# A change to a kernel

A Trainium2 kernel in Tile. Each change is traced through the code before it is run; then its result is given, and at the end why.

## The inputs

From the reference program:

~~~python
D_MODEL = 1024
BATCH = 1
SEQ = 512
DEPTH = 2
CHUNK = 64
Q_BLOCK = 128
PLE_DIM = 256
MLA_HEADS = 4
MLA_NOPE = 64
MLA_ROPE = 32
MLA_V = 64
MLA_Q_RANK = 192
MLA_KV_RANK = 128
ROPE_THETA = 10000.0
DIFF_HEADS = 4
DIFF_QK = 64
DIFF_V = 2 * DIFF_QK
SB_HEADS = 4
SB_D = 64
REL_BUCKETS = 32
REL_MAX_DIST = 128
N_EXPERTS = 16
N_GROUPS = 4
EXPERTS_PER_GROUP = N_EXPERTS // N_GROUPS
TOP_K = 2
D_EXPERT = 512
MLA_IN = MLA_Q_RANK + MLA_KV_RANK + MLA_ROPE
DIFF_IN = 2 * DIFF_HEADS * 2 * DIFF_QK + DIFF_HEADS * DIFF_V
SB_IN = 3 * SB_HEADS * SB_D
D_IN = MLA_IN + DIFF_IN + SB_IN
D_MIX = MLA_HEADS * MLA_V + DIFF_HEADS * DIFF_V + SB_HEADS * SB_D
DEEPNORM_ALPHA = (2 * DEPTH) ** 0.25
DEEPNORM_BETA = (8 * DEPTH) ** -0.25
EPS = 1e-5
NEG_INF = -1e30
kernel_name = "hybrid_chunk_causal_mla_diff_stickbreak_moe"
~~~

The reference program's inputs, by name, type and shape:

~~~text
x: float32 [1, 512, 1024]
p: float32 [2, 1, 512, 256]
positions: int32 [1, 512]
w_in: float32 [2, 1024, 2656]
mla_q_norm: float32 [2, 192]
mla_w_uq: float32 [2, 192, 384]
mla_kv_norm: float32 [2, 128]
mla_w_ukv: float32 [2, 128, 512]
diff_lambda_q1: float32 [2, 64]
diff_lambda_k1: float32 [2, 64]
diff_lambda_q2: float32 [2, 64]
diff_lambda_k2: float32 [2, 64]
diff_subln: float32 [2, 128]
rel_bias: float32 [32, 4]
w_o: float32 [2, 1024, 1024]
ln1_g: float32 [2, 1024]
ln1_b: float32 [2, 1024]
router_w: float32 [1024, 16]
router_b: float32 [16]
w_gate: float32 [2, 16, 1024, 512]
w_up: float32 [2, 16, 1024, 512]
w_down: float32 [2, 16, 512, 1024]
ple_proj: float32 [2, 256, 1024]
ple_gate: float32 [2, 1024, 1024]
ln2_g: float32 [2, 1024]
ln2_b: float32 [2, 1024]
~~~

## The kernel

This version passes the check below. Parts that the changes do not touch are left out, as marked.

~~~python
import math
from contextlib import ExitStack
from fractions import Fraction
import concourse.bass as bass
import concourse.tile as tile
from concourse import mybir
from concourse._compat import with_exitstack
F32 = mybir.dt.float32
F32R = mybir.dt.float32r
BF = mybir.dt.bfloat16
I32 = mybir.dt.int32
U32 = mybir.dt.uint32
AF = mybir.ActivationFunctionType
OP = mybir.AluOpType
AX = mybir.AxisListType
NEG = -1e30
EPS = 1e-5
L, S, D, NT = 2, 512, 1024, 4
NE, DE = 16, 512
ALPHA = (2 * L) ** 0.25
LINE = 640
CAP = 112
B_AT = (1152, 512, 768, 0)
STEPS = [(None, 15), (-90, 14), (-63, 13), (-45, 12), (-31, 11), (-22, 10), (-15, 9), (-11, 8), (-7, 7), (-6, 6),
         (-5, 5), (-4, 4), (-3, 3), (-2, 2), (-1, 1), (0, 0), (1, 17), (2, 18), (3, 19), (4, 20), (5, 21), (6, 22),
         (7, 23), (8, 24), (12, 25), (16, 26), (23, 27), (32, 28), (46, 29), (64, 30), (91, 31)]
C_ID, C_IOTA = 0, 128
C_COL = 256
# ... lines 29 to 31 left out
C_KEEP = C_T8 + 8
C_STRICT, C_CHUNK, C_TRI = C_KEEP, C_KEEP + 128, C_KEEP + 192
C_ALL = C_TRI + 128
# ... lines 35 to 55 left out
TWO_PI = 2 * Fraction("3.14159265358979323846264338327950288419716939937510582")
def parts(x):
    out = []
    for bits in (9, 21, 48):
        v = Fraction(round(x * 2 ** bits), 2 ** bits)
        out.append(float(v))
        x -= v
    return out
def residue(w):
    x = Fraction(2) ** w
    return x - round(x / TWO_PI) * TWO_PI
@with_exitstack
def tile_kernel(ctx, tc, A, out):
    nc = tc.nc
    V, SC, PE, G = nc.vector, nc.scalar, nc.tensor, nc.gpsimd
    f32 = lambda ap: ap.bitcast(F32)
    one = ctx.enter_context(tc.tile_pool(name="one", bufs=1))
    w2 = ctx.enter_context(tc.tile_pool(name="w2", bufs=5))
    w4 = ctx.enter_context(tc.tile_pool(name="w4", bufs=4))
    sm = ctx.enter_context(tc.tile_pool(name="sm", bufs=4))
    ps = ctx.enter_context(tc.tile_pool(name="ps", bufs=2, space=bass.MemoryType.PSUM))
    dr = ctx.enter_context(tc.tile_pool(name="dr", bufs=1, space=bass.MemoryType.DRAM))
    FLEX = (10, 13)
    MRING = [(4, 6), (14, 15), (5, 7)]
    TEMP = 11
    LAST = 8
    TPOS = 3
    SLOTS = [i for i in range(15) if i not in (*FLEX, TEMP, LAST)]
    RA = one.tile([128, len(SLOTS), 2048], F32R, name="RA")
    NRAW = 3
    RAW = one.tile([128, NRAW, 2048], F32, name="RAW")
    VB = one.tile([128, 4096], F32, name="VB")
    CT = one.tile([128, C_KEEP], F32, name="CT")
    IDB = one.tile([128, 128], BF, name="IDB")
    STB = one.tile([128, 128], BF, name="STB")
    CHB = one.tile([128, 64], BF, name="CHB")
    IOB = one.tile([128, 128], BF, name="IOB")
    TRB = one.tile([128, 128], BF, name="TRB")
    ONB = one.tile([128, 128], BF, name="ONB")
    ONF = one.tile([128, 128], F32, name="ONF")
    MLA_FIRST = (3, 2)
    MLA_REST = "a1 a0 n3 n2 n1 t3 l3 n0 t2 l2 t1 l1 t0 l0"
    LAST_RING = [(14, 12), (5, 7), (0, 2), (1, 3), (4, 6)]
    ON_POOL = (0,)
    HALF = one.tile([128, 8], F32, name="HALF")
    lnp = ctx.enter_context(tc.tile_pool(name="lnp", bufs=1))
    RW = one.tile([128, 8, 32], F32R, name="RW")
    RB = one.tile([128, 16], F32, name="RB")
    ID = CT[:, C_ID:C_ID + 128]
    col = lambda k: CT[:, k:k + 1]
    bias_d = dr.tile([4, 128, 1280], F32, name="bias_d")
    row_d = dr.tile([4, LINE], F32, name="row_d")
    line_d = dr.tile([4, 128, LINE], F32, name="line_d")
    tab_d = dr.tile([3, 16, 512], F32, name="tab_d")
    h1_d = [dr.tile([S, D], F32, name=f"h1_{i}") for i in range(L)]
    h2_d = [dr.tile([S, D], F32, name=f"h2_{i}") for i in range(L)]
    ov_d = [dr.tile([2, 4, NE, 128], I32, name=f"ov_{i}") for i in range(L)]
    over_d = dr.tile([S, D], F32, name="over_d")
    y_d = [dr.tile([S, D], F32, name=f"y_{i}") for i in range(L)]
    def acc(tag="mm"):
        return ps.tile([128, 512], F32, tag=tag, name=tag)
    def trp():
        return ps.tile([128, 4, 128], F32, tag="tr", name="trp")
    def after(later, earlier, wait=mybir.DependencyClass.NoSync):
        for e in earlier:
            tc.add_manual_dep(later.ins, e.ins.name, mybir.DependencyInfo(wait, mybir.DependencyReason.DATA),
                              reason="order")
    def R(slot, off, n, k=None):
        ap = (RA[:, SLOTS.index(slot)] if slot in SLOTS else state[f"slot{slot}"])[:, off:off + n]
        return ap.rearrange("p (k n) -> p k n", k=k) if k else ap
    def bc(src, n):
        return bass.AP(tensor=src.tensor, offset=src.offset, ap=[[0, 128], [1, n]])
    def column(src, n):
        return bass.AP(tensor=src.tensor, offset=src.offset, ap=[[1, n], [1, 1]])
# ... lines 130 to 132 left out
    def take(name, dtype, tag="LN"):
        state[name] = lnp.tile([128, 2048], dtype, name=name, tag=tag)
    state = {"ring": [0, 1, 2], "hold": [], "first": [], "copies": []}
    take("LN", F32)
    def raw_chunk(pieces, n):
        i = state["ring"].pop(0)
        state["ring"].append(i)
        t = (RAW[:, i] if i < NRAW else state[f"raw{i}"])[:, :n]
        for view, src in pieces:
            d = nc.sync.dma_start(view(t), src)
            state["last_load"] = d
            if state["hold"]:
                after(d, state["hold"], mybir.DependencyClass.Sync)
        return t
    def split(src, hi, lo, scale=None):
        if scale is None:
            return [SC.copy(hi, src), V.tensor_sub(lo, src, f32(hi))]
        return [SC.activation(hi, src, AF.Copy, scale=scale),
                V.scalar_tensor_tensor(lo, src, scale, f32(hi), op0=OP.mult, op1=OP.subtract)]
    def convert(raw, pair, n):
        hi, lo = R(pair[0], 0, n), R(pair[1], 0, n)
        for a in range(0, n, 1024):
            b = min(n, a + 1024)
            after(SC.copy(hi[:, a:b], raw[:, a:b]), state["copies"])
            after(V.tensor_sub(lo[:, a:b], raw[:, a:b], f32(hi[:, a:b])), state["first"])
        return hi, lo
    def chunk512(src, pair):
        hi, lo = convert(raw_chunk([(k512, src)], 2048), pair, 2048)
        return k512(hi), k512(lo)
    def mm3(o, sh, sl, mh, ml, start, stop):
        PE.matmul(o, sh, mh, start=start, stop=False)
        PE.matmul(o, sh, ml, start=False, stop=False)
        return PE.matmul(o, sl, mh, start=False, stop=stop)
    HS = (0, 1, 2, 3)
    def hT(part, k):
        return R(HS[2 * part + k // 4], (k % 4) * 512, 512)
    def rows_to_T(row, t, tags=("tr", "tr")):
        subs, his = [], []
        for g in range(2):
            p = acc(tags[g]).rearrange("p (j n) -> p j n", j=4)
            for j in range(4):
                PE.transpose(p[:, j], row[:, tsl(4 * g + j)], ID)
            hi, lo = [R(HS[2 * i + g], 0, 2048, 4)[:, :, tsl(t)] for i in range(2)]
            done = split(p, hi, lo)
            subs.append(done[1])
            his.append(done[0])
        return subs, his
    def base(t, a=0, b=1024):
        return VB[:, t * 1024 + a:t * 1024 + b]
    VD = VB[:, :2048].rearrange("p (t n) -> p t n", t=4)
    VS = VB[:, 2048:3072].rearrange("p (t n) -> p t n", t=4)
    VM = RAW[:, 2, 1024:].rearrange("p (t n) -> p t n", t=4)
    SC.dma_start(CT, A["consts"][:, :C_KEEP])
    masks = w4.tile([128, C_ALL - C_KEEP], F32, name="masks", tag="w4")
# ... lines 187 to 190 left out
    for t in range(NT):
# ... lines 192 to 194 left out
        d = nc.sync.dma_start(place(t), A["x"][0, tsl(t), :])
        after(d, loads[-1:] if t else [])
        loads.append(d)
        if t == 0:
            rows_to_T(place(t), t)
    V.tensor_copy(IDB, ID)
    V.tensor_copy(STB, masks[:, C_STRICT - C_KEEP:C_STRICT - C_KEEP + 128])
    V.tensor_copy(CHB, masks[:, C_CHUNK - C_KEEP:C_CHUNK - C_KEEP + 64])
# ... lines 203 to 207 left out
    W_IN = [A["w_in"][l].rearrange("(k p) c -> p k c", p=128) for l in range(L)]
    def first_chunks(l):
        raw = first_raw if l == 0 else raw_chunk([(k256, W_IN[l][:, :, 2400:2656])], 2048)
        hi, lo = convert(raw, (5, 7), 2048)
        return k256(hi), k256(lo)
    def value_chunks(l):
        return [chunk512(W_IN[l][:, 4 * i:4 * i + 4, 1376:1888], ((4, 6), (5, 7))[i]) for i in range(2)]
    def layer_params(l):
        q = G if l == 0 else nc.sync
        gq = sm.tile([128, 4], F32, name="gq", bufs=1)
        V.memset(gq, 0.0)
# ... lines 219 to 223 left out
        lv = w2.tile([128, 4, 64], F32, name="lv", tag="w2")
# ... lines 225 to 227 left out
        le = sm.tile([128, 2], F32, name="le", bufs=1)
# ... lines 229 to 231 left out
    MAGIC = 1.5 * 2.0 ** 23
    def nearest(o, x, unit):
        V.tensor_scalar(o, x, MAGIC * unit, None, op0=OP.add)
        V.tensor_scalar(o, o, -MAGIC * unit, None, op0=OP.add)
    def axpy(o, x, s, y):
        V.scalar_tensor_tensor(o, x, s, y, op0=OP.mult, op1=OP.add)
    def rotary_tables():
        p64 = w2.tile([128, 64], I32, name="p64", tag="w2")
        G.dma_start(p64, bass.AP(tensor=pos.tensor, offset=pos.offset, ap=[[0, 16], [64, 8], [1, 64]]))
        ag = w4.tile([128, 10, 64], F32, name="ag", tag="w4")
# ... lines 242 to 268 left out
        halfpi = sm.tile([128, 1], F32, name="halfpi", bufs=1)
# ... lines 270 to 277 left out
    def router_weights():
        rwr = w2.tile([128, 8, 16], F32, name="rwr", tag="w2")
        G.dma_start(rwr, A["router_w"].rearrange("(k p) e -> p k e", p=128))
        split(rwr, RW[:, :, :16], RW[:, :, 16:])
        G.dma_start(RB, bc(A["router_b"], 16))
    def bias_lines():
        relb = sm.tile([32, 4], F32, name="relb", bufs=1)
        G.dma_start(relb, A["rel_bias"])
        oneh = w4.tile([32, LINE], F32, name="oneh", tag="w4")
        G.dma_start(oneh, A["onehot"])
        ln = w4.tile([4, LINE], F32, name="ln", tag="w4")
# ... lines 289 to 296 left out
    def position_flag():
        prow = w2.tile([1, 512], I32, name="prow", tag="w2")
        G.dma_start(prow, bass.AP(tensor=pos.tensor, offset=pos.offset, ap=[[512, 1], [1, 512]]))
        it = w2.tile([1, 512], I32, name="it", tag="w2")
        G.iota(it, pattern=[[-1, 512]], base=0, channel_multiplier=0)
        after(V.tensor_tensor(it, it, prow, op=OP.add), state["first"])
        V.tensor_tensor(it, it, prow[:, 0:1].to_broadcast([1, 512]), op=OP.bitwise_xor)
        df = w2.tile([1, 512], F32, name="df", tag="w2")
        V.tensor_scalar(df, it, 0.0, None, op0=OP.not_equal)
        mxd = sm.tile([1, 1], F32, name="mxd", bufs=1)
        V.tensor_reduce(mxd, df, axis=AX.X, op=OP.max)
        flag = sm.tile([1, 1], I32, name="flag", bufs=1)
        V.tensor_copy(flag, mxd)
        return flag
    def relative_bias(flag):
# ... lines 312 to 320 left out
        with cond.Else():
# ... lines 322 to 337 left out
            for qb in range(4):
# ... lines 339 to 342 left out
                for h in range(4):
                    for t, b in STEPS:
                        data = rbc[:, b, h:h + 1].to_broadcast([128, n])
                        if t is None:
                            V.tensor_copy(bt[:, :n], data)
                        else:
                            V.tensor_scalar(rel[:, 1, :n], rel[:, 0, :n], float(t), None, op0=OP.is_ge)
                            V.copy_predicated(bt[:, :n], rel[:, 1, :n].bitcast(U32), data)
                    nc.sync.dma_start(bias_d[h, :, B_AT[qb]:B_AT[qb] + n], bt[:, :n])
    for l in range(L):
# ... lines 353 to 357 left out
        def project_vd():
            vd = value_chunks(l)
            for t in range(NT):
                p = acc()
                for k in range(8):
                    w = vd[k // 4]
                    mm3(p, hT(0, k)[:, tsl(t)], hT(1, k)[:, tsl(t)], w[0][:, k % 4], w[1][:, k % 4], k == 0, k == 7)
                SC.copy(VD[:, t], p)
        def project_vs():
            for t in range(NT):
                p = acc()
                for k in range(8):
                    if l == 0 and k == 4 and t + 1 < NT:
                        state["first"], state["copies"] = rows_to_T(place(t + 1), t + 1)
                    mm3(p[:, :256], hT(0, k)[:, tsl(t)], hT(1, k)[:, tsl(t)], vs[0][:, k], vs[1][:, k], k == 0, k == 7)
                SC.copy(VS[:, t], p[:, :256])
        ring = [(4, 6), (5, 7)]
        def turn(ring=ring):
            ring.append(ring.pop(0))
            return ring[-1]
        def in_chunk(ranges, pair=None):
            n = sum(b - a for a, b in ranges)
            pieces, o = [], 0
            for a, b in ranges:
                pieces.append((lambda t, o=o, m=b - a: t.rearrange("p (k c) -> p k c", k=8)[:, :, o:o + m],
                               W_IN[l][:, :, a:b]))
                o += b - a
            hi, lo = convert(raw_chunk(pieces, 8 * n), pair or turn(), 8 * n)
            return (hi.rearrange("p (k c) -> p k c", k=8), lo.rearrange("p (k c) -> p k c", k=8))
        def proj_T(w, c0):
            p = acc()
            for k in range(8):
                mm3(p, w[0][:, k, c0:c0 + 128], w[1][:, k, c0:c0 + 128], hT(0, k), hT(1, k), k == 0, k == 7)
            return p
        def proj_qk(q0, k0, qslot, kslot, ko, pair=None):
            w = in_chunk([(q0, q0 + 128), (k0, k0 + 128)], pair)
            kl = R(qslot, 1024, 512)
            pq, heads = proj_T(w, 0), []
            for o in range(2):
                rows, others = slice(64 * o, 64 * o + 64), slice(64 - 64 * o, 128 - 64 * o)
                q, k = R(qslot, 512 * o, 512), R(kslot, ko + 512 * o, 512)
                split(pq[rows], q[rows], q[others], 0.125)
                heads.append((q, k, kl, rows, others))
            pk = proj_T(w, 128)
            for q, k, kl, rows, others in heads:
                split(pk[rows], k[rows], kl[rows])
                G.tensor_copy(k[others], f32(k[rows]))
            return heads
        def scores_packed(head, qb):
            q, k, kl, rows, others = head
            s = acc("s")
            n = max(256, 128 * (qb + 1))
            PE.matmul(s[:, :n], q[:, tsl(qb)], k[:, :n], start=True, stop=False)
            PE.matmul(s[:, :n], q[rows, tsl(qb)], kl[rows, :n], start=False, stop=False)
            return s
        def scores(qh, ql, kh, kl, qb, rows):
            s = acc("s")
            n = max(256, 128 * (qb + 1))
            mm3(s[:, :n], qh[:rows, tsl(qb)], ql[:rows, tsl(qb)], kh[:rows, :n], kl[:rows, :n], True, False)
            return s
        def to_PT(P, n, eng):
            p = trp()
            for kb in range(n // 128):
                PE.transpose(p[:, kb], P[:, tsl(kb)], ID)
            pt = w2.tile([128, 512], F32, name="pt", tag="w2")
            src = p.rearrange("p a b -> p (a b)")[:, :n]
            (SC.copy if eng is SC else V.tensor_copy)(pt[:, :n], src)
            return pt
        MIX = [[R(s, o + 512 * i, 512) for i in range(2)]
               for s, o in ((14, 0), (14, 1024), (11, 0), (11, 1024), (9, 0), (9, 1024), (8, 0), (8, 1024))]
        sig, exps = [], []
        def attend_sb(j, heads):
            av = acc("av")
            for qb in range(4):
                n = 128 * (qb + 1)
                pts = []
                for o in range(2):
                    s = scores_packed(heads[o], qb)
                    PE.matmul(s[:, n - 128:n], IDB, STB, start=False, stop=True)
                    E = w4.tile([128, 2, 512], F32, name="E", tag="w4")
                    sig.append(SC.activation(E[:, 1, :n], s[:, :n], AF.Sigmoid, scale=-1.0))
                    sig.append(SC.activation(E[:, 0, :n], s[:, :n], AF.Sigmoid))
                    pr = w2.tile([128, 512], F32, name="pr", tag="w2")
                    rev = E[:, 1, 1:n][:, ::-1]
                    V.tensor_tensor_scan(pr[:, :n - 1][:, ::-1], rev, rev, 1.0, OP.mult, OP.bypass)
                    V.tensor_tensor(E[:, 0, :n - 1], E[:, 0, :n - 1], pr[:, :n - 1], op=OP.mult)
                    pts.append(to_PT(E[:, 0], n, SC))
                for kb in range(qb + 1):
                    for o in range(2):
                        PE.matmul(av[64 * o:64 * o + 64, tsl(qb)], VS[:, kb, (2 * j + o) * 64:(2 * j + o + 1) * 64],
                                  pts[o][:, tsl(kb)], start=kb == 0, stop=kb == qb)
            split(av, MIX[6 + j][0], MIX[6 + j][1])
        nlam = sm.tile([128, 1], F32, name="nlam", bufs=1)
        def attend_diff(h, heads):
            op_ = acc("av").rearrange("p (a b) -> p a b", a=4)
            rz4 = sm.tile([128, 4], F32, name="rz4")
            ss = sm.tile([128, 4], F32, name="ss")
            bias = []
            if h % 2 == 0:
                LN = state["LN"]
                nc.sync.dma_start(LN[:, :1280], bias_d[h])
                bias = [LN[:, B_AT[qb]:B_AT[qb] + 128 * qb + 128] for qb in range(4)]
            else:
                bt = w2.tile([128, 512], F32, name="bt", tag="w2")
                LN = state["LN"]
                nc.sync.dma_start(LN[:, 1280:], bias_d[h, :, :768])
                nc.sync.dma_start(bt, bias_d[h, :, 768:])
                bias = [bt[:, 384:], LN[:, 1792:], bt[:, :384], LN[:, 1280:1792]]
            for qb in range(4):
                n = 128 * (qb + 1)
                E = w4.tile([128, 2, 512], F32, name="E", tag="w4")
                mx = sm.tile([128, 2], F32, name="mx2")
                z = sm.tile([128, 2], F32, name="z2")
                for m in range(2):
                    s = scores_packed(heads[m], qb)
                    PE.matmul(s[:, n - 64:n], IDB, CHB, start=False, stop=True)
                    V.tensor_tensor_reduce(E[:, m, :n], s[:, :n], bias[qb], scale=1.0, scalar=-3.0e38,
                                           op0=OP.add, op1=OP.max, accum_out=mx[:, m:m + 1])
                    nb = sm.tile([128, 1], F32, name="nb2")
                    V.tensor_scalar(nb, mx[:, m:m + 1], -1.0, None, op0=OP.mult)
                    exps.append(SC.activation(E[:, m, :n], E[:, m, :n], AF.Exp, bias=nb, accum_out=z[:, m:m + 1]))
                rz2 = sm.tile([128, 1], F32, name="rz2")
                V.reciprocal(rz2, z[:, 1:2])
                V.reciprocal(rz4[:, qb:qb + 1], z[:, 0:1])
                c = sm.tile([128, 1], F32, name="c")
                V.scalar_tensor_tensor(c, z[:, 0:1], nlam, rz2, op0=OP.mult, op1=OP.mult)
                V.scalar_tensor_tensor(E[:, 0, :n], E[:, 1, :n], c, E[:, 0, :n], op0=OP.mult, op1=OP.add)
                pt = to_PT(E[:, 0], n, SC)
                for kb in range(qb + 1):
                    PE.matmul(op_[:, qb], pt[:, tsl(kb)], VD[:, kb, tsl(h)], start=kb == 0, stop=kb == qb)
            on = w2.tile([128, 4, 128], F32, name="on", tag="w2")
            for qb in range(4):
                SC.activation(on[:, qb], op_[:, qb], AF.Square, scale=rz4[:, qb:qb + 1], accum_out=ss[:, qb:qb + 1])
            vs_ = sm.tile([128, 4], F32, name="vs")
            V.tensor_scalar(vs_, ss, 1.0 / 128, EPS, op0=OP.mult, op1=OP.add)
            fs = sm.tile([128, 4], F32, name="fs")
            G.tensor_tensor(fs, vs_, HALF[:, :4], op=OP.pow)
            V.scalar_tensor_tensor(fs, fs, 1.0 - lam_init, rz4, op0=OP.mult, op1=OP.mult)
            for qb in range(4):
                V.tensor_scalar(on[:, qb], op_[:, qb], fs[:, qb:qb + 1], None, op0=OP.mult)
            def finish(later=[]):
                p = trp()
                for qb in range(4):
                    after(PE.transpose(p[:, qb], on[:, qb], ID), later)
                split(p.rearrange("p a b -> p (a b)"), MIX[2 + h][0], MIX[2 + h][1], gq[:, 3:4])
            return finish
        MQK = [[R(h, 512 * i, 512) for i in range(4)] for h in range(4)]
        cq = [[R(13, 512 * (2 * i + j), 512) for j in range(2)] for i in range(2)]
        ck = [R(10, 512 * j, 512) for j in range(2)]
        qr_hl = [R(10, 1024 + 512 * j, 512) for j in range(2)]
        SWAP = [(i + 16) % 32 for i in range(32)]
        rsq = sm.tile([128, 2, 4], F32, name="rsq", bufs=1)
        m2 = lambda ap: ap.rearrange("p h n -> p (h n)")
        def project_mla():
            wm = in_chunk([(0, 192), (288, 352)])
            wk = in_chunk([(192, 320)])
            pa1 = proj_T(wm, 0)
            split(pa1, cq[0][0], cq[0][1], gq[:, 0:1])
            sq = RAW[:, 2, 1024:].rearrange("p (a n) -> p a n", a=2)
            SC.activation(sq[:, 0], pa1, AF.Square)
            pa2 = proj_T(wm, 128)
            pb = proj_T(wk, 0)
            split(pa2, cq[1][0], cq[1][1], gq[:, 1:2])
            SC.activation(sq[:64, 1], pa2[:64], AF.Square)
            ROPE = RAW[:, 2, :1024].rearrange("p (a n) -> p a n", a=2)
            nc.sync.dma_start(ROPE[:, 0], bass.AP(tensor=tab_d.tensor, offset=tab_d.offset,
                                            ap=[[0, 8], [512, 16], [1, 512]]))
            nc.sync.dma_start(ROPE[:, 1], bass.AP(tensor=tab_d.tensor, offset=tab_d.offset + 8192,
                                            ap=[[0, 4], [8192, 2], [512, 16], [1, 512]]))
            kr = w4.tile([128, 2, 512], F32, name="kr", tag="w4")
            V.stream_shuffle(kr[64:96, 0], pa2[96:128], SWAP)
            V.tensor_tensor(kr[64:96, 1], pa2[96:128], ROPE[96:128, 0], op=OP.mult)
            V.tensor_tensor(kr[64:96, 0], kr[64:96, 0], ROPE[64:96, 1], op=OP.mult)
            V.tensor_add(kr[64:96, 0], kr[64:96, 0], kr[64:96, 1])
            split(kr[64:96, 0], MQK[0][2][64:96], MQK[0][3][64:96])
            for h in range(1, 4):
                G.dma_start(R(h, 1024, 1024)[64:96], R(0, 1024, 1024)[64:96])
            ckg = w2.tile([128, 512], F32, name="ckg", tag="w2")
            SC.activation(ckg, pb, AF.Copy, scale=gq[:, 2:3])
            sqk = w2.tile([128, 512], F32, name="sqk", tag="w2")
            SC.activation(sqk, pb, AF.Square)
            stp = acc("s")
            for t in range(NT):
                PE.matmul(stp[:, 4 + t:5 + t], sqk[:, tsl(t)], ONF[:, :1], start=True, stop=True)
            for t in range(NT):
                PE.matmul(stp[:, t:t + 1], sq[:, 0, tsl(t)], ONF[:, :1], start=True, stop=False)
                PE.matmul(stp[:, t:t + 1], sq[:64, 1, tsl(t)], ONF[:64, :1], start=False, stop=True)
            nv = sm.tile([128, 8], F32, name="nv", bufs=1)
            V.tensor_scalar(nv[:, :4], stp[:, :4], 1.0 / 192, EPS, op0=OP.mult, op1=OP.add)
            V.tensor_scalar(nv[:, 4:], stp[:, 4:8], 1.0 / 128, EPS, op0=OP.mult, op1=OP.add)
            nr = sm.tile([128, 8], F32, name="nr", bufs=1)
            G.tensor_tensor(nr, nv, HALF, op=OP.pow)
            V.tensor_scalar(rsq[:, 0], nr[:, :4], 96 ** -0.5, None, op0=OP.mult)
            V.tensor_scalar(rsq[:, 1], nr[:, :4], -(96 ** -0.5), None, op0=OP.mult)
            dg = w2.tile([128, 4, 128], F32, name="dg", tag="w2")
            for t in range(NT):
                V.tensor_scalar(dg[:, t], ID, nr[:, 4 + t:5 + t], None, op0=OP.mult)
            prb = acc("s")
            PE.matmul(prb, ONF, dg.rearrange("p t n -> p (t n)"), start=True, stop=True)
            V.tensor_tensor(ckg, ckg, prb, op=OP.mult)
            split(ckg, ck[0], ck[1])
            return ROPE
        def up_mla(ROPE):
            uq, ukv = A["mla_w_uq"][l], A["mla_w_ukv"][l]
            raw = raw_chunk([(lambda t: t[:, 0:384], uq[0:128]), (lambda t: t[:64, 384:768], uq[128:192]),
                             (lambda t: t[64:, 384:768], uq[0:64]), (lambda t: t[:, 768:1280], ukv)], 1280)
            UN, UR, UKV = [], [], []
            for s_ in turn():
                u = R(s_, 0, 1280)
                UN.append(u[:, 0:512].rearrange("p (k h n) -> p k h n", k=2, h=4))
                UR.append(u[:, 512:768].rearrange("p (k h n) -> p k h n", k=2, h=4))
                UKV.append(u[:, 768:1280].rearrange("p (s h n) -> p s h n", s=2, h=4))
            rq = raw[:, :768].rearrange("p (k h n) -> p k h n", k=2, h=4)
            for kt in range(2):
                split(rq[:, kt, :, 64:96], UR[0][:, kt], UR[1][:, kt])
                split(rq[:, kt, :, 0:64], UN[0][:, kt], UN[1][:, kt])
            rk = raw[:, 768:].rearrange("p (h s n) -> p s h n", s=2, h=4)
            for i in range(2):
                split(rk[:, i], UKV[0][:, i], UKV[1][:, i])
            p = acc()
            for kt in range(2):
                mm3(p, m2(UR[0][:, kt]), m2(UR[1][:, kt]), cq[kt][0], cq[kt][1], kt == 0, kt == 1)
            qs = RAW[:, 2, 1024:].rearrange("p (a n) -> p a n", a=2)
            V.stream_shuffle(qs[:, 0], p, SWAP)
            V.tensor_tensor(qs[:, 1], p, ROPE[:, 0], op=OP.mult)
            V.tensor_tensor(qs[:, 0], qs[:, 0], ROPE[:, 1], op=OP.mult)
            V.tensor_add(qs[:, 0], qs[:, 0], qs[:, 1])
            split(qs[:, 0], qr_hl[0], qr_hl[1])
            for h in range(4):
                G.dma_start(R(h, 0, 1024)[64:96], R(10, 1024, 1024)[32 * h:32 * h + 32])
            return UN, UKV
        def up_rest(UN, UKV):
            for j in range(2):
                p = acc()
                for kt in range(2):
                    mm3(p, m2(UN[0][:, kt, 2 * j:2 * j + 2]), m2(UN[1][:, kt, 2 * j:2 * j + 2]),
                        cq[kt][0], cq[kt][1], kt == 0, kt == 1)
                for o in range(2):
                    split(p[64 * o:64 * o + 64], MQK[2 * j + o][0][:64], MQK[2 * j + o][1][:64])
            for j in range(2):
                p = acc()
                mm3(p, m2(UKV[0][:, 0, 2 * j:2 * j + 2]), m2(UKV[1][:, 0, 2 * j:2 * j + 2]), ck[0], ck[1], True, True)
                for o in range(2):
                    split(p[64 * o:64 * o + 64], MQK[2 * j + o][2][:64], MQK[2 * j + o][3][:64])
            for t in range(NT):
                p = acc()
                mm3(p[:, :256], ck[0][:, tsl(t)], ck[1][:, tsl(t)], m2(UKV[0][:, 1]), m2(UKV[1][:, 1]), True, True)
                SC.copy(VM[:, t], p[:, :256])
        def attend_mla(qb):
            n = 128 * (qb + 1)
            av = acc("av").rearrange("p (j n) -> p j n", j=4)
            for j in range(2):
                pts = []
                for o in range(2):
                    h = 2 * j + o
                    s = scores(*MQK[h], qb, rows=96)
                    PE.matmul(s[:, n - 64:n], IDB, CHB, start=False, stop=True)
                    mx = sm.tile([128, 1], F32, name="mx")
                    V.tensor_reduce(mx, s[:, :n], axis=AX.X, op=OP.max)
                    nb = sm.tile([128, 1], F32, name="nb")
                    V.tensor_tensor(nb, mx, rsq[:, 1, qb:qb + 1], op=OP.mult)
                    P = w2.tile([128, 512], F32, name="P", tag="w2")
                    z = sm.tile([128, 1], F32, name="z")
                    exps.append(SC.activation(P[:, :n], s[:, :n], AF.Exp, bias=nb, scale=rsq[:, 0, qb:qb + 1],
                                              accum_out=z))
                    rz = sm.tile([128, 1], F32, name="rz")
                    V.reciprocal(rz, z)
                    V.tensor_scalar(P[:, :n], P[:, :n], rz, None, op0=OP.mult)
                    pts.append(to_PT(P, n, SC if o else V))
                for kb in range(qb + 1):
                    for o in range(2):
                        PE.matmul(av[64 * o:64 * o + 64, j], VM[:, kb, (2 * j + o) * 64:(2 * j + o + 1) * 64],
                                  pts[o][:, tsl(kb)], start=kb == 0, stop=kb == qb)
            for j in range(2):
                split(av[:, j], MIX[j][0][:, tsl(qb)], MIX[j][1][:, tsl(qb)])
        SBQ = lambda j, *a: proj_qk(1888 + 128 * j, 2144 + 128 * j, *a)
        DQ = lambda h, *a: proj_qk(352 + 128 * h, 864 + 128 * h, *a)
        def relative():
            if l > 0:
                return
            relative_bias(flag)
        def zero_sums():
            if l > 0:
                return
            zero = w4.tile([128, 1024], F32, name="zero", tag="w4")
            G.memset(zero, 0.0)
            for i in range(L):
                for t in range(NT):
                    nc.sync.dma_start(y_d[i][tsl(t), :], zero)
        project_vs()
        if l == 0:
            flag = position_flag()
            bias_lines()
            params = layer_params(0)
            rotary_tables()
        sb = [SBQ(0, 8, 9, 0, (11, 14))]
        sb.append(SBQ(1, 12, 9, 1024, (10, 13)))
        state["copies"] = []
        relative()
        attend_sb(0, sb[0])
        project_vd()
        attend_sb(1, sb[1])
        gq, le = params
        dq = [DQ(0, 11, 10, 0, (13, 14))]
        state["hold"], state["first"] = [], []
        lam = SC.activation(le, le, AF.Exp)
        after(lam, sig)
        V.scalar_tensor_tensor(nlam, le[:, 1:2], -lam_init, le[:, 0:1], op0=OP.add, op1=OP.subtract)
        dq.append(DQ(1, 13, 10, 1024))
        finish = attend_diff(0, dq[0])
        if l == 0:
            router_weights()
        dq.append(DQ(2, 9, 14, 0))
        finish()
        finish = attend_diff(1, dq[1])
        zero_sums()
        dq.append(DQ(3, 12, 14, 1024))
        finish()
        w_o = A["w_o"][l].rearrange("(k p) c -> p k c", p=128)
        h_src = A["x"][0] if l == 0 else h2_d[l - 1]
        def w_o_chunk(ks, half, pair):
            pieces = [(lambda v, i=i: k512(v)[:, i:i + 2], w_o[:, ks[i]:ks[i] + 2, half * 512:(half + 1) * 512])
                      for i in (0, 2)]
            hi, lo = convert(raw_chunk(pieces, 2048), pair, 2048)
            return {k: (k512(hi)[:, i], k512(lo)[:, i]) for i, k in enumerate(ks)}
        def project_o(WO, half, t, ks, scale, total=None):
            p = acc()
            for k in ks:
                mm3(p, MIX[k][0][:, tsl(t)], MIX[k][1][:, tsl(t)], WO[k][0], WO[k][1], k == ks[0], k == ks[-1])
            b = base(t, 512 * half, 512 * half + 512)
            if total is None:
                V.scalar_tensor_tensor(b, b, scale, p, op0=OP.mult, op1=OP.add)
            else:
                V.tensor_tensor_reduce(b, p, b, scale=scale, scalar=0.0, op0=OP.add, op1=OP.add, accum_out=total)
        EARLY, LATE = (6, 7, 2, 3), (4, 5, 0, 1)
        ORDER = "2mrE3u"
        later = None
        wop, WO = [], []
        todo = [(half, t) for half in range(2) for t in (3, 2, 0, 1)]
        def next_weights():
            WO.append(w_o_chunk(EARLY, len(WO), wop[len(WO)]))
        finish = None
        for c in ORDER:
            if c == "m":
                ROPE = project_mla()
                wop.append(ring[-1])
            elif c == "r":
                ups = up_mla(ROPE)
                wop.append(ring[-1])
            elif c == "u":
                up_rest(*ups)
            elif c == "E":
                next_weights()
                for t in (3, 2):
                    nc.sync.dma_start(base(t), h_src[tsl(t), :])
                for i in range(2):
                    half, t = todo.pop(0)
                    project_o(WO[half], half, t, EARLY, ALPHA)
            else:
                later = attend_diff(int(c), dq[int(c)])
            if finish:
                finish()
            finish, later = later, None
        nc.sync.dma_start(state["LN"][:, :1024], bc(A["ln1_g"][l], 1024))
        nc.sync.dma_start(state["LN"][:, 1024:], bc(A["ln1_b"][l], 1024))
        next_weights()
        for t in (0, 1):
            nc.sync.dma_start(base(t), h_src[tsl(t), :])
        for t in MLA_FIRST:
            attend_mla(t)
        for half, t in todo:
            project_o(WO[half], half, t, EARLY, ALPHA)
        WO = [w_o_chunk(LATE, half, ((4, 6), (10, 13))[half]) for half in range(2)]
        mring = MRING[:]
        prow_ = w4.tile([128, 4, 256], F32, name="prow_", tag="w4")
        nc.sync.dma_start(prow_, A["p"][l, 0].rearrange("(t p) d -> p t d", p=128))
        pT = [[R(12, 512 * (2 * i + kd), 512) for kd in range(2)] for i in range(2)]
        for kd in range(2):
            p = trp()
            for t in range(NT):
                PE.transpose(p[:, t], prow_[:, t, tsl(kd)], ID)
            split(p.rearrange("p a b -> p (a b)"), pT[0][kd], pT[1][kd], 0.5)
        wg = A["ple_gate"][l].rearrange("(k p) c -> p k c", p=128)
        wp = A["ple_proj"][l].rearrange("(k p) c -> p k c", p=128)
        def proj_weights(q):
            pr_ = w2.tile([128, 512], F32, name="pr_", tag="w2")
            nc.sync.dma_start(k256(pr_), wp[:, :, q * 256:(q + 1) * 256])
            pj = w4.tile([128, 2, 512], F32R, name="pj", tag="w4")
            split(pr_, pj[:, 0], pj[:, 1])
            return [k256(pj[:, i]) for i in range(2)]
        def gate_weights(q, pair):
            src = wg[:, :, q * 256:(q + 1) * 256]
            return [k256(x) for x in convert(raw_chunk([(k256, src)], 2048), pair, 2048)]
        def embed(q, t, g0, pj):
            p = acc("s" if q or t < 2 else "mm")
            for k in range(8):
                mm3(p[:, :256], hT(0, k)[:, tsl(t)], hT(1, k)[:, tsl(t)], g0[0][:, k], g0[1][:, k], k == 0, k == 7)
            for kd in range(2):
                mm3(p[:, 256:], pT[0][kd][:, tsl(t)], pT[1][kd][:, tsl(t)], pj[0][:, kd], pj[1][:, kd],
                    kd == 0, kd == 1)
            th = w2.tile([128, 512], F32, name="th", tag="w2")
            SC.activation(th[:, :256], p[:, :256], AF.Tanh, scale=0.5)
            prod = V.scalar_tensor_tensor(th[:, :256], th[:, :256], 1.0, p[:, 256:], op0=OP.add, op1=OP.mult)
            if q == 0 and t >= 2:
                after(prod, [ohs_made])
            b = base(t, 256 * q, 256 * q + 256)
            V.scalar_tensor_tensor(b, b, ALPHA, th[:, :256], op0=OP.mult, op1=OP.add)
        pows, squares = {}, {}
        LN = state["LN"]
        def first_norm(t):
            row = base(t)
            sums = sm.tile([128, 3], F32, name="sums")
            for half in range(2):
                project_o(WO[half], half, t, LATE, 1.0, sums[:, half:half + 1])
            nm = sm.tile([128, 1], F32, name="nm")
            V.tensor_scalar(nm, sums[:, 0:1], sums[:, 1:2], -1.0 / 1024, op0=OP.add, op1=OP.mult)
            sq = RAW[:, 2, :1024]
            squares[t] = SC.activation(sq, row, AF.Square, bias=nm, accum_out=sums[:, 2:3])
            z = w4.tile([128, 1024], F32, name="z", tag="w4")
            V.scalar_tensor_tensor(z, row, nm, LN[:, :1024], op0=OP.add, op1=OP.mult)
            ve = sm.tile([128, 1], F32, name="ve")
            V.tensor_scalar(ve, sums[:, 2:3], 1.0 / 1024, EPS, op0=OP.mult, op1=OP.add)
            rs = sm.tile([128, 1], F32, name="rs")
# ... lines 781 to 786 left out
        def logits(t):
            for k in range(8):
                PE.matmul(plg[:, t, :32], hT(0, k)[:, tsl(t)], RW[:, k], start=k == 0, stop=False)
                PE.matmul(plg[:, t, :16], hT(1, k)[:, tsl(t)], RW[:, k, :16], start=False, stop=k == 7)
        plg = None
        for c in MLA_REST.split():
            t = int(c[1])
            if c[0] == "a":
                attend_mla(t)
# ... lines 796 to 803 left out
        for e in exps:
            after(e, [lam])
        state["ring"] = [0, 1, 2]
        ew0 = gate_weights(0, (5, 7)), proj_weights(0)
        T4 = lambda n, dt=F32: sm.tile([128, 4, 16], dt, name=n, bufs=1)
        T8 = lambda n, dt=F32: sm.tile([128, 2, 4, 16], dt, name=n, bufs=1)
        sco = T4("sco")
        lgs = sm.tile([128, 4, 32], F32, name="lgs", bufs=1)
# ... lines 812 to 819 left out
        pr = w2.tile([128, 16, 6], F32, name="pr6", tag="w2")
# ... lines 821 to 824 left out
        grs = sm.tile([128, 4, 4], F32, name="grs", bufs=1)
        V.tensor_reduce(grs.rearrange("p t g -> p (t g)"), pr, axis=AX.X, op=OP.max)
        fm = sm.tile([128, 4], F32, name="fm")
        V.tensor_reduce(fm, grs, axis=AX.X, op=OP.max)
        key = sm.tile([128, 4, 4], F32, name="key", bufs=2)
        V.tensor_tensor(key, grs, fm[:, :, None].to_broadcast([128, 4, 4]), op=OP.is_equal)
        V.tensor_tensor(key, key, CT[:, None, C_W4:C_W4 + 4].to_broadcast([128, 4, 4]), op=OP.mult)
        fm = sm.tile([128, 4], F32, name="fm")
# ... lines 833 to 839 left out
        top = sm.tile([128, 4, 8], F32, name="top", bufs=1)
        tix = sm.tile([128, 4, 8], U32, name="tix", bufs=1)
# ... lines 842 to 845 left out
        tif = sm.tile([128, 2, 4], F32, name="tif", bufs=1)
# ... lines 847 to 861 left out
        B = sm.tile([128, 2, 4, 80], BF, name="B", bufs=1)
# ... lines 863 to 865 left out
        rank = sm.tile([128, 8], F32, name="rank", bufs=1)
# ... lines 867 to 869 left out
        def slot_tables(j, name):
            pv = acc("av")
            ohs = w2.tile([128, 8, 128], BF, name="ohs", tag="w2")
            for i in range(8):
                made = V.tensor_scalar(ohs[:, i], IOB, float(CAP + 128 * (j - 1) if j else 0), rank[:, i:i + 1],
                                       op0=OP.add, op1=OP.is_equal)
                for m in range(2):
                    PE.matmul(pv[:, :16], ohs[:, i], c8(B)[:, i, 16 * m:16 * m + 16], start=i + m == 0, stop=i + m == 8)
            ti = sm.tile([128, 16], I32, name=f"ti{name}", bufs=1)
# ... lines 879 to 883 left out
            vv = sm.tile([128, 48], F32, name="vv", bufs=1)
            SC.copy(vv, pv[:, 32:80])
            gs = sm.tile([128, 16], F32, name=f"gs{name}", bufs=1)
# ... lines 887 to 889 left out
        def gate_parts(made):
            after(V.tensor_tensor(tmp, oh, sco[:, None].to_broadcast([128, 2, 4, 16]), op=OP.mult), [made])
            gate = sm.tile([128, 2, 4], F32, name="gate", bufs=1)
            g8 = gate.rearrange("p c t -> p (c t)")
            V.tensor_reduce(g8, c8(tmp), axis=AX.X, op=OP.add)
            den = sm.tile([128, 4], F32, name="den", bufs=1)
# ... lines 896 to 898 left out
            for i in range(3):
                gb = sm.tile([128, 8], BF, name="gb", bufs=2)
# ... lines 901 to 908 left out
        cmx = sm.tile([128, 1], F32, name="cmx", bufs=1)
        V.tensor_reduce(cmx, prk[:, 64:80], axis=AX.X, op=OP.max)
        cmi = sm.tile([128, 1], I32, name="cmi", bufs=1)
        V.tensor_copy(cmi, cmx)
        def gather(dst, idx):
            G.indirect_dma_start(out=dst, out_offset=None, in_=h1_d[l],
                                 in_offset=bass.IndirectOffsetOnAxis(ap=idx.bitcast(U32), axis=0),
                                 bounds_check=S - 1, oob_is_err=False)
        def scatter(src, idx, dst):
            G.indirect_dma_start(out=dst, out_offset=bass.IndirectOffsetOnAxis(ap=idx.bitcast(U32), axis=0),
                                 in_=src, in_offset=None, bounds_check=S - 1, oob_is_err=False, compute_op=OP.add)
# ... lines 920 to 922 left out
        def load_tokens(e):
            xg = w4.tile([128, 1024], F32, name="xg", tag="w4")[:CAP]
            G.memset(xg, 0.0)
            gather(xg, ti[:CAP, e:e + 1])
            xh, xl = [R(8 + e % 2, o, 8 * CAP, 8) for o in (0, 1024)]
            for g in range(2):
                p = trp()
                for jj in range(4):
                    PE.transpose(p[:, jj, :CAP], xg[:, tsl(4 * g + jj)], ID[:CAP, :CAP])
                split(p[:, :, :CAP], xh[:, 4 * g:4 * g + 4], xl[:, 4 * g:4 * g + 4])
            return xh, xl
        def expert_chunk(w, e, i):
            src = wdn[e, :, :, i * 512:(i + 1) * 512] if w == "d" else {"g": wgt, "u": wup}[w][e, :, 4 * i:4 * i + 4]
            return chunk512(src, turn(mring))
        def first_matmul(w, e, xs, between=None):
            p = acc(("mm", "av")[e % 2])[:CAP]
            for i in range(2):
                if (e, w) == (0, "g"):
                    state["first"], state["copies"] = [pows[0]], [his[-1] if i else squares[0]]
                if (e, w, i) == (0, "u", 1):
                    state["first"] = [ohs_made]
                hi, lo = expert_chunk(w, e, i)
                state["first"], state["copies"] = [], []
                for kk_ in range(4):
                    k = 4 * i + kk_
                    made = mm3(p, xs[0][:, k], xs[1][:, k], hi[:, kk_], lo[:, kk_], k == 0, k == 7)
                    if between and k == BETWEEN:
                        between([made])
            return p
        def overflow():
            most = nc.values_load(cmi[0:1, 0:1], min_val=0, max_val=S)
            with tc.If(most > CAP):
# ... lines 955 to 958 left out
                zero = w4.tile([128, 1024], F32, name="zero", tag="w4")
# ... lines 960 to 962 left out
                W = RAW[:, state["ring"][0]].rearrange("p (k c) -> p k c", k=4)
                with tc.For_i(0, NE, 1) as e:
                    for j in range(4):
                        idx = []
                        for i in range(2):
                            ix = sm.tile([128, 1], I32, name=f"ix{i}")
                            nc.sync.dma_start(ix, ov_d[l][i, j, bass.ds(e, 1), :].rearrange("e s -> s e"))
                            idx.append(ix)
                        xg = w4.tile([128, 1024], F32, name="xg", tag="w4")
                        G.memset(xg, 0.0)
                        gather(xg, idx[0])
                        xt = w4.tile([128, 8, 128], F32, name="xt", tag="w4")
                        for g in range(2):
                            p = trp()
                            for jj in range(4):
                                PE.transpose(p[:, jj], xg[:, tsl(4 * g + jj)], ID)
                            SC.copy(xt[:, 4 * g:4 * g + 4], p)
                        pgu = []
# ... lines 981 to 988 left out
                        sg = w2.tile([128, 512], F32, name="sg", tag="w2")
# ... lines 990 to 992 left out
                        for kd in range(4):
                            PE.transpose(p[:, kd], sg[:, tsl(kd)], ID)
                        ht = w2.tile([128, 4, 128], F32, name="ht", tag="w2")
                        SC.copy(ht, p)
                        yt = w4.tile([128, 1024], F32, name="yt", tag="w4")
# ... lines 998 to 1013 left out
        BETWEEN = 3
        EMBEDS = {2: 1, 6: 2, 10: 3}
        xs = load_tokens(0)
        pg = first_matmul("g", 0, xs)
        for e in range(NE):
            sg = w2.tile([128, 512], F32, name="sg", tag="w2")[:CAP]
            SC.activation(sg, pg, AF.Silu)
            xn = load_tokens(e + 1) if e + 1 < NE else None
            pu = first_matmul("u", e, xs)
            V.tensor_tensor(sg, sg, pu, op=OP.mult)
            turned = []
            def turn_hidden(earlier):
                for i in range(2):
                    x = w2.tile([128, 512], F32R, name=f"ht{i}", tag="w2")[:, :4 * CAP]
                    turned.append(x.rearrange("p (k n) -> p k n", k=4))
                p = trp()
                for kd in range(4):
                    after(PE.transpose(p[:, kd, :CAP], sg[:, tsl(kd)], ID[:CAP, :CAP]), earlier)
                return split(p[:, :, :CAP], *turned)
            def ln2_weights():
                take("LN", F32)
                for i, nme in enumerate(("ln2_g", "ln2_b")):
                    d = nc.sync.dma_start(state["LN"][:, 1024 * i:1024 * i + 1024], bc(A[nme][l], 1024))
                    after(d, [state["last_load"]])
                    after(d, [y_in[2]], mybir.DependencyClass.Sync)
            def down(half, p):
                hi, lo = expert_chunk("d", e, half)
                for kd in range(4):
                    mm3(p, turned[0][:, kd], turned[1][:, kd], hi[:, kd], lo[:, kd], kd == 0, kd == 3)
                return p
            def weigh(p, half):
                SC.activation(yt[:, half * 512:(half + 1) * 512], p, AF.Copy, scale=gs[:CAP, e:e + 1])
# ... lines 1046 to 1063 left out
            else:
# ... lines 1065 to 1073 left out
                yt = w4.tile([128, 1024], F32, name="yt", tag="w4")[:CAP]
# ... lines 1075 to 1078 left out
            if e == NE - 2:
                if l + 1 < L:
                    params = layer_params(l + 1)
                tok = sm.tile([128, 1], F32, name="tok", bufs=1)
                V.tensor_copy(tok, ti[:, NE - 1:])
        LN = state["LN"]
        chain = {}
        def norm_sums(t):
            row = w4.tile([128, 1024], F32, name="row", tag="w4")
            sums = sm.tile([128, 3], F32, name="sums")
# ... lines 1089 to 1094 left out
            nm = sm.tile([128, 1], F32, name="nm")
# ... lines 1096 to 1098 left out
        def norm_scale(t, row, sums, nm):
            chain["z", t] = V.scalar_tensor_tensor(row, row, nm, LN[:, :1024], op0=OP.add, op1=OP.mult)
            ve = sm.tile([128, 1], F32, name="ve")
            chain["v", t] = V.tensor_scalar(ve, sums[:, 2:3], 1.0 / 1024, EPS, op0=OP.mult, op1=OP.add)
            rs = sm.tile([128, 1], F32, name="rs")
            chain["p", t] = G.tensor_tensor(rs, ve, HALF[:, 0:1], op=OP.pow)
            return rs
        def norm_out(t, row, rs):
            if t in ON_POOL:
                for i in range(2):
                    c = slice(512 * i, 512 * i + 512)
                    SC.activation(row[:, c], row[:, c], AF.Copy, scale=rs)
                    G.tensor_tensor(row[:, c], row[:, c], LN[:, 1024 + c.start:1024 + c.stop], op=OP.add)
            else:
                chain["f", t] = V.scalar_tensor_tensor(row, row, rs, LN[:, 1024:], op0=OP.mult, op1=OP.add)
            if l + 1 < L:
                nc.sync.dma_start(h2_d[l][tsl(t), :], row)
                rows_to_T(row, t)
            else:
                nc.sync.dma_start(out[0, tsl(t), :], row)
        at = {}
# ... lines 1120 to 1133 left out
        for a, b in zip(order, order[1:]):
            after(chain[b], [chain[a]])
        state["first"] = [chain["f", 3]]
        state["hold"] = y_in
_INS = ['x', 'p', 'positions', 'w_in', 'mla_q_norm', 'mla_w_uq', 'mla_kv_norm', 'mla_w_ukv',
# ... lines 1139 to 1141 left out
def kernel(**inputs):
# ... lines 1143 to 1149 left out
    for name, a in named.items():
        arrays[f"in_{name}_dram"] = a
        args[name] = nc.dram_tensor(f"in_{name}_dram", a.shape, mybir.dt.from_np(a.dtype), kind="ExternalInput").ap()
    res = nc.dram_tensor("out_0_dram", (1, S, D), F32, kind="ExternalOutput").ap()
# ... lines 1154 to 1158 left out
~~~

## The check

Each version is built for the chip and then run in the instruction-level simulator with its race detector on. The run must end, and the outputs must be finite and agree with the reference within bounds. A version can fail by a data race, a semaphore race, a deadlock, NaN or inf, wrong values, a read of memory that it has not written, or a refusal by the build. The simulator fills memory that was never written with NaN and refuses most reads of bytes that still belong to an earlier tile. Tile gives a tile its slot at its first write; tiles of one tag take their slots in the order in which the code first writes them, while other ready work may be reordered; a deadlock over slots is found when the kernel is built.

## Change 1, to the kernel above

~~~diff
--- before.py
+++ after.py
@@ -448,7 +448,7 @@
                                   pts[o][:, tsl(kb)], start=kb == 0, stop=kb == qb)
             split(av, MIX[6 + j][0], MIX[6 + j][1])
         nlam = sm.tile([128, 1], F32, name="nlam", bufs=1)
-        def attend_diff(h, heads):
+        def attend_diff(h, heads, pending=None):
             op_ = acc("av").rearrange("p (a b) -> p a b", a=4)
             rz4 = sm.tile([128, 4], F32, name="rz4")
             ss = sm.tile([128, 4], F32, name="ss")
@@ -464,6 +464,8 @@
                 nc.sync.dma_start(bt, bias_d[h, :, 768:])
                 bias = [bt[:, 384:], LN[:, 1792:], bt[:, :384], LN[:, 1280:1792]]
             for qb in range(4):
+                if qb == 2 and pending:
+                    pending()
                 n = 128 * (qb + 1)
                 E = w4.tile([128, 2, 512], F32, name="E", tag="w4")
                 mx = sm.tile([128, 2], F32, name="mx2")
@@ -495,10 +497,10 @@
             V.scalar_tensor_tensor(fs, fs, 1.0 - lam_init, rz4, op0=OP.mult, op1=OP.mult)
             for qb in range(4):
                 V.tensor_scalar(on[:, qb], op_[:, qb], fs[:, qb:qb + 1], None, op0=OP.mult)
-            def finish(later=[]):
+            def finish():
                 p = trp()
                 for qb in range(4):
-                    after(PE.transpose(p[:, qb], on[:, qb], ID), later)
+                    PE.transpose(p[:, qb], on[:, qb], ID)
                 split(p.rearrange("p a b -> p (a b)"), MIX[2 + h][0], MIX[2 + h][1], gq[:, 3:4])
             return finish
         MQK = [[R(h, 512 * i, 512) for i in range(4)] for h in range(4)]
@@ -513,7 +515,7 @@
             wk = in_chunk([(192, 320)])
             pa1 = proj_T(wm, 0)
             split(pa1, cq[0][0], cq[0][1], gq[:, 0:1])
-            sq = RAW[:, 2, 1024:].rearrange("p (a n) -> p a n", a=2)
+            sq = w4.tile([128, 2, 512], F32, name="sq", tag="w4")
             SC.activation(sq[:, 0], pa1, AF.Square)
             pa2 = proj_T(wm, 128)
             pb = proj_T(wk, 0)
@@ -536,6 +538,8 @@
             SC.activation(ckg, pb, AF.Copy, scale=gq[:, 2:3])
             sqk = w2.tile([128, 512], F32, name="sqk", tag="w2")
             SC.activation(sqk, pb, AF.Square)
+            return ROPE, (sq, sqk, ckg)
+        def latent_norm(sq, sqk, ckg):
             stp = acc("s")
             for t in range(NT):
                 PE.matmul(stp[:, 4 + t:5 + t], sqk[:, tsl(t)], ONF[:, :1], start=True, stop=True)
@@ -556,7 +560,6 @@
             PE.matmul(prb, ONF, dg.rearrange("p t n -> p (t n)"), start=True, stop=True)
             V.tensor_tensor(ckg, ckg, prb, op=OP.mult)
             split(ckg, ck[0], ck[1])
-            return ROPE
         def up_mla(ROPE):
             uq, ukv = A["mla_w_uq"][l], A["mla_w_ukv"][l]
             raw = raw_chunk([(lambda t: t[:, 0:384], uq[0:128]), (lambda t: t[:64, 384:768], uq[128:192]),
@@ -668,11 +671,9 @@
         if l == 0:
             router_weights()
         dq.append(DQ(2, 9, 14, 0))
-        finish()
-        finish = attend_diff(1, dq[1])
+        finish = attend_diff(1, dq[1], finish)
         zero_sums()
         dq.append(DQ(3, 12, 14, 1024))
-        finish()
         w_o = A["w_o"][l].rearrange("(k p) c -> p k c", p=128)
         h_src = A["x"][0] if l == 0 else h2_d[l - 1]
         def w_o_chunk(ks, half, pair):
@@ -691,18 +692,18 @@
                 V.tensor_tensor_reduce(b, p, b, scale=scale, scalar=0.0, op0=OP.add, op1=OP.add, accum_out=total)
         EARLY, LATE = (6, 7, 2, 3), (4, 5, 0, 1)
         ORDER = "2mrE3u"
-        later = None
         wop, WO = [], []
         todo = [(half, t) for half in range(2) for t in (3, 2, 0, 1)]
         def next_weights():
             WO.append(w_o_chunk(EARLY, len(WO), wop[len(WO)]))
-        finish = None
         for c in ORDER:
             if c == "m":
-                ROPE = project_mla()
+                ROPE, stats = project_mla()
                 wop.append(ring[-1])
+                finish()
             elif c == "r":
                 ups = up_mla(ROPE)
+                latent_norm(*stats)
                 wop.append(ring[-1])
             elif c == "u":
                 up_rest(*ups)
@@ -714,10 +715,7 @@
                     half, t = todo.pop(0)
                     project_o(WO[half], half, t, EARLY, ALPHA)
             else:
-                later = attend_diff(int(c), dq[int(c)])
-            if finish:
-                finish()
-            finish, later = later, None
+                finish = attend_diff(int(c), dq[int(c)], finish if c == "2" else None)
         nc.sync.dma_start(state["LN"][:, :1024], bc(A["ln1_g"][l], 1024))
         nc.sync.dma_start(state["LN"][:, 1024:], bc(A["ln1_b"][l], 1024))
         next_weights()
@@ -725,6 +723,9 @@
             nc.sync.dma_start(base(t), h_src[tsl(t), :])
         for t in MLA_FIRST:
             attend_mla(t)
+            if finish:
+                finish()
+            finish = None
         for half, t in todo:
             project_o(WO[half], half, t, EARLY, ALPHA)
         WO = [w_o_chunk(LATE, half, ((4, 6), (10, 13))[half]) for half in range(2)]
~~~

### Trace

1. Hunks in order.
   - `attend_diff` gains `pending`.
   - `pending()` is called at the top of the qb == 2 trip. It touches one "tr" PSUM tile, the previous head's `on` (tag w2) and one MIX pair.
   - `finish` loses `later`.
   - `sq` moves from `RAW[:, 2, 1024:]` to a w4 tile of [128, 2, 512] F32.
   - `project_mla` is cut in two. The tail becomes `latent_norm(sq, sqk, ckg)`, which touches tag "s", `nv`, `nr`, `rsq`, `dg` and `ck`.
   - The first two `finish()` calls move into attend_diff(1) and attend_diff(2).
   - In the ORDER loop `finish()` runs after "m", and `latent_norm` runs after `up_mla`.
   - The finish of head 3 moves behind the first `attend_mla`.

2. Does every head finish exactly once? `finish = attend_diff(0, dq[0])` gives f0. `attend_diff(1, dq[1], finish)` runs f0 and returns f1. At "2", `finish if c == "2" else None` passes f1, and f2 comes back. At "m", `finish()` runs f2. "r" and "E" leave the name alone. At "3" None is passed, so the stale f2 is not called again, and f3 is stored. "u" does nothing. In the MLA_FIRST loop, t = 3 runs f3 and sets None; t = 2 skips. Each head runs once, and layer 1 starts again from f0.

3. Are the mixes written before they are read? f0 to f3 write MIX[2] to MIX[5]: slot 11 at 0, slot 11 at 1024, slot 9 at 0, slot 9 at 1024. `project_o(..., EARLY, ...)` at "E" reads 6, 7, 2, 3. f0 and f1 are issued before that, and 6 and 7 come from `attend_sb`. LATE = (4, 5, 0, 1) is read only in `first_norm`, whose visible call to `project_o` stands after the MLA_FIRST loop, so f2 and f3 precede it.

4. Do the moved finishes overwrite live heads? f0 now runs while attend_diff(1) is half done. That head reads q and kl in slot 13 and k in slot 10 from 1024, while f0 writes slot 11, which held only head 0's q and kl. f1 runs inside attend_diff(2), which reads slot 9 for q and kl and slot 14 for k; f1 writes slot 11 from 1024. f2 writes slot 9 at 0..1024 after all of head 2's scores, as before. f3 writes slot 9 at 1024..2048, where head 2's kl lay, after head 2 has ended. `attend_mla` reads slots 0 to 3 and writes MIX[0..1] in slot 14. Nothing live is lost.

5. Can w2 (five slots) block? `on` now lives longer. In attend_diff(1), on0, `bt`, pt0 and pt1 are four; in layer 0 `rwr` is released after its split. At qb = 2, f0's transposes stand before pt2, so on0 is free by then. `bt` is last read at qb = 2 (`bt[:, :384]`); pt3 and on1 find room. In attend_diff(2) only on1, the pts and, at the end, on2 are held.

6. Project and norm: on2, `ckg` and `sqk` are three. f2 follows "m" and releases on2. `up_mla` takes no w2 tile, and `dg` is then the third live one. No wait turns back.

7. The tight place is attend_mla(3) with on3 held until after it. First writes are P0, pt0, P1, pt1: with on3, five. P2 needs a slot. P0 is read last by its own `PE.transpose` calls, which precede, so P0's slot is free. pt2 takes P1's in the same way. P3 can take P2's slot, free after P2's own `PE.transpose` calls. pt3 needs pt0's or pt1's slot, released by the j = 0 `av` matmuls, which need only pt0, pt1 and VM. Would slots handed out strictly in rotation send P2 to on3's slot, and so wait on f3, whose "tr" tile comes later? The slots come from a pool of free ones, and four keep circulating, so P2 does not depend on on3. This closes, though it is the narrowest point.

8. PSUM. f0 and f1 take a "tr" tile between `to_PT` tiles. There are two such buffers, each drained by its own copy or split. `op_` is read by the Square and by the scaling into `on`, so the "av" bank does not stay held for the finish. The pending transposes write another bank than the open `op_`, so its accumulation bits are safe: the Trainium skill's PSUM page confines the clearing by a first matmul to the bank and quadrants written. `pending()` comes between whole column groups in any case.

9. The new `sq`: 2 * 512 * 4 = 4096 bytes, equal to `zero`, `z` and `xg` of w4, so the tag does not grow. Writes are `sq[:, 0]` in full and `sq[:64, 1]`. Reads are `sq[:, 0, tsl(t)]` and `sq[:64, 1, tsl(t)]`; the unwritten upper half of plane 1 is never read. It remains live through `up_mla`, which takes no w4 tile; the next E tiles follow `latent_norm`. Both matmul operands stay F32.

10. Why the move matters: `up_mla` writes `qs = RAW[:, 2, 1024:]`, the old home of `sq`. With `latent_norm` after it, the old place would have held overwritten squares. The separate tile removes that overlap. `qs[:, 0]` and `qs[:, 1]` are written in full before they are read, and VM is written by `up_rest`.

11. Does anything in `up_mla` need the norm? It reads `cq`, split from pa1 and pa2 with only gq applied, and ROPE. It reads neither `ck` nor `rsq`. `ck` (slot 10, 0..1024) is first read in `up_rest` at "u", and `rsq` in `attend_mla`; both follow "r". `qr_hl` occupies slot 10 from 1024, disjoint from `ck`. Head 0's and head 1's keys in slot 10 are dead after attend_diff(1).

12. The weight ring: `latent_norm` calls neither `turn` nor `raw_chunk`, so `wop.append(ring[-1])` after "r" records the same pair. `stats` unpacks in the order sq, sqk, ckg, matching the parameters. The pow on G reads SBUF `nv` and `HALF`, not PSUM, so the rule that GpSimd has no PSUM port is kept.

13. The start of VB: `base(0)` and `base(1)` overwrite VD after attend_diff(3). f3 reads `on`, not VD. `gq` is rewritten for the next layer only in the expert loop. The lines of `first_norm` and `layer_params` left out do not bear on this.

14. Weighing: no fault was found. The riskiest access is on3 held across attend_mla(3) in w2, closed by P0's release after `PE.transpose(p[:, kb], P[:, tsl(kb)], ID)`. The longer-lived squares are closed by `sq = w4.tile(...)`. The forecast is that the version will pass, with a slot deadlock as the residual risk.

Verdict before the run: it passes the check (chance of passing: 90 in 100).

### Result

The version passed the check. It also gave the right result on a Trainium2 chip.

## Why change 1 passed

A near version produced NaN or inf:

~~~text
NonfiniteError: nr_2866 has 256 nan elements, 50%
~~~

From that version to this one:

~~~diff
--- before.py
+++ after.py
@@ -516,5 +516,5 @@
             pa1 = proj_T(wm, 0)
             split(pa1, cq[0][0], cq[0][1], gq[:, 0:1])
-            sq = RAW[:, 2, 1024:].rearrange("p (a n) -> p a n", a=2)
+            sq = w4.tile([128, 2, 512], F32, name="sq", tag="w4")
             SC.activation(sq[:, 0], pa1, AF.Square)
             pa2 = proj_T(wm, 128)
~~~

The riskiest spot is the squares that `latent_norm` now reads after `up_mla`. `up_mla` writes `qs = RAW[:, 2, 1024:]`, the bytes where `sq` used to lie. The line that keeps it right is `sq = w4.tile([128, 2, 512], F32, name="sq", tag="w4")`.

The near version differs in that line only. There, by the printed order, the `stp` matmuls that read `sq` sum `qs`: rotated queries in plane 0 and cosine products in plane 1, both signed. A column sum divided by 192 can then be negative, and `G.tensor_tensor(nr, nv, HALF, op=OP.pow)` gives NaN for a negative base if `HALF` holds a fractional power (its fill is not printed; -0.5 is likely). The message names `nr`, the output of that instruction. Its 256 elements at 50% imply 512 counted; `nr` has 128 * 8 = 1024, and the four columns fed by `sq` have 512. Why 512 were counted is not settled by the message.

The original kernel had `sq` at the old place safely because the norm was finished inside `project_mla`, before `up_mla` wrote `qs`. The rule comes from the code: bytes reused by name are valid only until the next writer in program order. Tile orders the accesses; it does not keep the old value.

The trace in hindsight. The forecast was right, and step 10 decided it: it named `qs` as the writer that would have replaced the squares, which is what the near version shows. Step 9 gave the size of the new tile correctly: 2 * 512 * 4 = 4096 bytes. Step 7 rested on slots being handed out from a free pool rather than in rotation; the pass settles that no deadlock arises in w2 with `on` of head 3 held across the first `attend_mla`. The result also settles the moved finishes and the two-part norm, in the check and on the chip.

To carry over. When the reading half of a computation is moved past another function, look for every writer of its scratch bytes in between, including views of the same buffer under another name such as `sq` and `qs`.
